# A change to a kernel

A Trainium2 kernel in Tile for eight cores. Each change is traced through the code before it is run; then its result is given, and at the end why.

## The inputs

From the reference program:

~~~python
D_MODEL = 1024
BATCH = 1
SEQ = 256
DEPTH = 2
A_HEADS = 4
A_DIM = 64
B_GROUPS = 4
B_GROUP_DIM = 128
B_CHUNK = 128
C_HEADS = 4
C_DIM = 128
C_IDX_HEADS = 8
C_IDX_DIM = 64
C_TOPK_MAX = 256
MEM_LEN = 256
M_HEADS = 4
M_DIM = 128
P_HEADS = 8
P_QDIM = 256
P_NKEYS = 128
P_EXPERTS = P_NKEYS * P_NKEYS
P_TOPK = 16
P_CHUNK = 128
REL_BUCKETS = 32
REL_MAX_DIST = 128
N_BIAS_HEADS = A_HEADS + C_HEADS
Q_BLOCK = 128
N_BRANCH = 3
EPS = 1e-6
BRANCH_W = 512
SPLITS = (
    A_HEADS * 2 * A_DIM,
    A_HEADS * 2 * A_DIM,
    A_HEADS * 2 * A_DIM,
    B_GROUPS * B_GROUP_DIM,
    B_GROUPS * B_GROUP_DIM,
    C_HEADS * C_DIM,
    C_DIM,
    C_DIM,
    C_IDX_HEADS * C_IDX_DIM,
    C_IDX_DIM,
    C_IDX_HEADS,
    N_BRANCH * D_MODEL,
)
D_IN = sum(SPLITS)
SPLIT_POINTS = tuple(int(v) for v in np.cumsum(SPLITS)[:-1])
kernel_name = "hybrid_diffattn_gmlp_dsa_peer"
_drawn_inputs = setup_float32
def setup_float32(seed: int = 0) -> dict:
    key = jax.random.key(0)
    ks = iter(jax.random.split(key, 48))
    L, D = DEPTH, D_MODEL
    nrm = lambda shape, s: jax.random.normal(next(ks), shape, jnp.float32) * s
    gain = lambda shape: 1.0 + 0.05 * jax.random.normal(next(ks), shape, jnp.float32)
    return {
        "x": nrm((BATCH, SEQ, D), 1.0),
        "mem": nrm((BATCH, MEM_LEN, D), 1.0),
        "rel_bias": nrm((REL_BUCKETS, N_BIAS_HEADS), 0.5),
        "norm_mix": gain((L, D)),
        "w_in": nrm((L, D, D_IN), D ** -0.5),
        "a_q_gain": gain((L, A_DIM)),
        "a_k_gain": gain((L, A_DIM)),
        "a_lq1": nrm((L, A_DIM), 0.1),
        "a_lk1": nrm((L, A_DIM), 0.1),
        "a_lq2": nrm((L, A_DIM), 0.1),
        "a_lk2": nrm((L, A_DIM), 0.1),
        "a_subln_gain": gain((L, 2 * A_DIM)),
        "b_v_gain": gain((L, B_GROUPS * B_GROUP_DIM)),
        "b_w_s": nrm((L, B_GROUPS, B_CHUNK, B_CHUNK), 0.5 * B_CHUNK ** -0.5),
        "b_b_s": 1.0 + nrm((L, B_GROUPS, B_CHUNK), 0.1),
        "c_q_gain": gain((L, C_DIM)),
        "c_k_gain": gain((L, C_DIM)),
        "w_br_a": nrm((L, BRANCH_W, D), BRANCH_W ** -0.5),
        "w_br_b": nrm((L, BRANCH_W, D), BRANCH_W ** -0.5),
        "w_br_c": nrm((L, BRANCH_W, D), BRANCH_W ** -0.5),
        "w_mix_out": nrm((L, D, D), D ** -0.5),
        "norm_mem": gain((L, D)),
        "norm_memsrc": gain((L, D)),
        "m_wq": nrm((L, D, M_HEADS * M_DIM), D ** -0.5),
        "m_wkv": nrm((L, D, 2 * M_HEADS * M_DIM), D ** -0.5),
        "m_q_gain": gain((L, M_DIM)),
        "m_k_gain": gain((L, M_DIM)),
        "m_wo": nrm((L, M_HEADS * M_DIM, D), (M_HEADS * M_DIM) ** -0.5),
        "norm_peer": gain((L, D)),
        "p_wq": nrm((L, D, P_HEADS * P_QDIM), D ** -0.5),
        "p_subkey1": nrm((L, P_NKEYS, P_QDIM // 2), (P_QDIM // 2) ** -0.5),
        "p_subkey2": nrm((L, P_NKEYS, P_QDIM // 2), (P_QDIM // 2) ** -0.5),
        "p_u": nrm((L, P_EXPERTS, D), D ** -0.5),
        "p_v": nrm((L, P_EXPERTS, D), P_HEADS ** -0.5),
    }
def setup_float32(seed=0):
    import zlib
    import numpy as np
    out = dict(_drawn_inputs(seed))
    spreads = {}
    factors = {}
    for name, (base, spread) in spreads.items():
        noise = np.random.default_rng([zlib.crc32(name.encode()), seed]).standard_normal(out[name].shape)
        drawn = base * np.exp(spread * noise) if base else spread * noise
        out[name] = jnp.asarray(drawn.astype(out[name].dtype))
    for name, factor in factors.items():
        out[name] = (out[name] * factor).astype(out[name].dtype)
    return out
def setup_inputs():
    return {k: jnp.asarray(v).astype(jnp.bfloat16) for k, v in setup_float32(0).items()}
~~~

## The kernel

This version passes the check below. Parts that the changes do not touch are left out, as marked.

~~~python
import math
import ml_dtypes
import numpy as np
import concourse.bass as bass
from concourse import mybir
ACT = mybir.ActivationFunctionType
OP = mybir.AluOpType
AX = mybir.AxisListType
BF = mybir.dt.bfloat16
FH = mybir.dt.float16
F32 = mybir.dt.float32
U32 = mybir.dt.uint32
G8 = [list(range(8))]
EPS = 1e-6
NEG = -1e30
ALL = ("core_a", "core_b", "hbm")
QUAD = ("core_a", "core_b")
OFF_QA, OFF_KA, OFF_VA, OFF_ZU, OFF_ZV, OFF_CQ = 0, 512, 1024, 1536, 2048, 2560
OFF_CK, OFF_GT = 3072, 3912
CX_CK, CX_CV, CX_IQ, CX_IK, CX_IW = 0, 128, 256, 768, 832
def input_shard_spec():
    return {
        "m_wq": (None, None, QUAD),
        "m_wo": (None, None, ALL),
        "w_br_a": (None, None, ALL),
        "w_br_b": (None, None, ALL),
        "w_br_c": (None, None, ALL),
        "w_mix_out": (None, None, ALL),
        "p_wq": (None, None, ALL),
        "p_u": (None, ALL, None),
        "p_v": (None, ALL, None),
        "b_w_s": (None, QUAD, None, None),
        "b_v_gain": (None, QUAD),
        "b_b_s": (None, QUAD, None),
    }
def bucket_table():
    d = np.arange(512) - 255
    dist = -d
    n = np.maximum(dist, 0)
    nf = np.maximum(n, 1).astype(np.float32)
    t = np.log(nf / np.float32(16)) / np.float32(math.log(128 / 16)) * np.float32(16)
    large = np.minimum(16 + t.astype(np.int32), 31)
    b = np.where(n < 16, n, large)
    oh = np.zeros((33, 640), np.float32)
    for m in range(512):
        if dist[m] < 0:
            oh[32, m] = 1
        else:
            oh[b[m], m] = 1
    oh[32, 512:] = 1
    return oh.astype(ml_dtypes.bfloat16)
class K:
    pass
def kernel(tc, ins, outs):
    nc = tc.nc
    out = outs[0]
    ins = {k: v[tuple(slice(None) for _ in v.shape)] for k, v in ins.items()}
    pid = nc.partition_id()
    hd = pid // 2
    blk = pid % 2
    def bits(a):
        return np.ascontiguousarray(a.astype(np.float16)).view(np.uint16).view(ml_dtypes.bfloat16)
    cid = np.eye(128)
    c_all = nc.inline_tensor(
        np.concatenate(
            [
                cid.astype(ml_dtypes.bfloat16),
                bits(cid),
                np.kron(np.eye(2), np.ones((64, 64)) / 64.0).astype(ml_dtypes.bfloat16),
                np.tril(np.ones((128, 128))).astype(ml_dtypes.bfloat16),
                bits(np.tile(np.arange(16), (128, 1))),
                bits(np.tile(np.repeat(np.arange(128), 4), (128, 1))),
            ],
            axis=1,
        ),
        name="c_all",
    )
    pos = np.arange(384)[None, :] - 128 > np.arange(128)[:, None]
    c_cm = nc.inline_tensor((pos * np.float32(NEG)).astype(ml_dtypes.bfloat16), name="c_cm")
    c_oh = nc.inline_tensor(bucket_table(), name="c_oh")
    from contextlib import ExitStack
    with ExitStack() as es:
        P = lambda name, bufs=1, **kw: es.enter_context(tc.tile_pool(name=name, bufs=bufs, **kw))
        cons = P("cons")
        wts = P("wts")
        act = P("act")
        psum = es.enter_context(tc.tile_pool(name="ps", bufs=1, space=bass.MemoryType.PSUM))
        dram = es.enter_context(tc.tile_pool(name="dr", bufs=1, space=bass.MemoryType.DRAM))
        cnt = [0]
        share = {}
        for t in ("XS", "XG", "tn_xn", "rl", "Mall", "XN", "gsA", "grA", "part", "fin", "gt", "Yall"):
            share[t] = ("A4", 4)
        for t in ("gel", "big8", "memT", "XM"):
            share[t] = ("B8", 2)
        for t in ("XQ", "Oall", "dgw", "gsB", "grB", "tn_junk"):
            share[t] = ("Q2", 4)
        for t in ("iqT", "tk_work", "a_p", "mg", "mg2", "mhk", "pqT", "cand", "pk_wk2", "eq", "sc1", "oh"):
            share[t] = ("W1", 6)
        for t in ("xb", "xf", "red", "xo", "mhq"):
            share[t] = ("H5", 1)
        def T(shape, dt, tag, bufs=1, pool=act):
            cnt[0] += 1
            tag, bufs = share.get(tag, (tag, bufs))
            return pool.tile(list(shape), dt, name=f"{tag}_{cnt[0]}", tag=tag, bufs=bufs)
        def PS(shape=(128, 512), dt=F32, tag="mm", bufs=6):
            cnt[0] += 1
            return psum.tile(list(shape), dt, name=f"{tag}{cnt[0]}", tag=tag, bufs=bufs)
        def PT(shape):
            return PS(shape, FH, "tr", 2)
        V, S, PL = nc.vector, nc.scalar, nc.gpsimd
        def dep(a, b, sync=False):
            tc.add_manual_dep(
                a.ins,
                b.ins.name,
                mybir.DependencyInfo(
                    mybir.DependencyClass.Sync if sync else mybir.DependencyClass.NoSync, mybir.DependencyReason.DATA
                ),
                reason="order",
            )
        tables = {"E": "natural_log_exp_and_others", "G": "gelu_and_others"}
        group = {ACT.Exp: "E", ACT.Ln: "E", ACT.Gelu: "G", ACT.Tanh: "G"}
        at = K()
        at.cur, at.load, at.users = "E", S.preload_act_table_set(tables["E"]), []
        def A(out_, in_, func, **kw):
            g = group[func]
            if g != at.cur:
                ld = S.preload_act_table_set(tables[g])
                for u in at.users:
                    dep(ld, u)
                if at.load is not None and not at.users:
                    dep(ld, at.load)
                at.cur, at.load, at.users = g, ld, []
            i = S.activation(out_, in_, func, **kw)
            dep(i, at.load)
            at.users.append(i)
            return i
        pe = K()
        pe.last, pe.gate, pe.strict = None, None, False
        def chain(i):
            if pe.gate is not None:
                dep(i, pe.gate)
                pe.gate = None
            if pe.strict and pe.last is not None:
                dep(i, pe.last)
            pe.last = i
            return i
        def mm(*a, **kw):
            i = nc.tensor.matmul(*a, **kw)
            return chain(i)
        def warm(k):
            ps = PS([128, 256], F32)
            for _ in range(k):
                i = nc.tensor.matmul(ps[:], idb, call[:, 528:784], start=True, stop=True)
                dep(i, pe.last)
                pe.last = pe.gate = i
        bulkq = []
        def bulk(out_, in_, lag=0, gate=None):
            i = nc.sync.dma_start(out=out_, in_=in_)
            if lag and len(bulkq) >= lag:
                dep(i, bulkq[-lag], True)
            if gate is not None:
                dep(i, gate, True)
            bulkq.append(i)
            return i
        x_sb = T([128, 2, 1024], BF, "big8", 1)
        xv = ins["x"][0].rearrange("(a p) d -> p a d", p=128)
        for a in range(2):
            nc.sync.dma_start(out=x_sb[:, a], in_=xv[:, a])
        call = cons.tile([128, 1040], BF, name="call")
        nc.scalar.dma_start(out=call[:], in_=c_all[:, :])
        idb, blk64, tril = call[:, 0:128], call[:, 256:384], call[:, 384:512]
        idh = call[:, 128:256].bitcast(FH)
        iota = call[:, 512:528].bitcast(FH)
        iota4 = call[:, 528:1040].bitcast(FH).rearrange("p (i t) -> p i t", t=4)
        idf = cons.tile([128, 128], F32, name="idf")
        V.tensor_copy(idf[:], idb)
        rows = cons.tile([16, 128], BF, name="rows")
        nc.scalar.dma_start(out=rows[:], in_=ins["norm_mix"].rearrange("l (k p) -> (l k) p", p=128))
        relb = cons.tile([33, 2], BF, name="relb")
        V.memset(relb[:], NEG)
        nc.scalar.dma_start(out=relb[0:32, 0:1], in_=ins["rel_bias"][:, bass.ds(hd, 1)])
        nc.scalar.dma_start(out=relb[0:32, 1:2], in_=ins["rel_bias"][:, bass.ds(hd + 4, 1)])
        oh = T([33, 384], BF, "sc1")
        nc.scalar.dma_start(out=oh[:], in_=c_oh[:, bass.ds(128 - blk * 128, 384)])
        xo_sb = T([128, 2, 128], BF, "xo", 1)
        nc.scalar.dma_start(out=xo_sb[:], in_=xv[:, :, bass.ds(pid * 128, 128)])
        cmask = cons.tile([128, 256], BF, name="cmask")
        nc.scalar.dma_start(out=cmask[:], in_=c_cm[:, bass.ds(128 - blk * 128, 256)])
        onesb = cons.tile([128, 128], BF, name="onesb")
        V.memset(onesb[:], 1.0)
        o128 = cons.tile([128, 128], BF, name="o128")
        V.memset(o128[:], 1.0 / 128)
        onesf = cons.tile([128, 128], F32, name="onesf")
        V.memset(onesf[:], 1.0)
        epst = cons.tile([128, 1], F32, name="epst")
        V.memset(epst[:], EPS)
        gT = cons.tile([128, 80], F32, name="gT")
        gcol = lambda j: gT[:, j:j + 2]
        g_cq, g_ck, g_mq, g_mk, g_sub, bscf, g_aq, g_ak = [gcol(64 + 2 * j) for j in range(8)]
        gallf = gT[:, 0:64].rearrange("p (i l k) -> p i l k", i=4, l=2)
        lam_init = [0.8 - 0.6 * math.exp(-0.3 * l) for l in range(2)]
        pg = PS([128, 16], BF, "tr", 2)
        nc.tensor.transpose(pg[:], rows[:], idb[0:16, 0:16])
        V.tensor_copy(gT[:, 0:16], pg[:])
        vgain = cons.tile([128, 2, 128], BF, name="vgain")
        lqk = T([128, 4, 2, 64], BF, "sc1")
        nlam = cons.tile([128, 2], F32, name="nlam")
        ws2 = cons.tile([128, 2, 128], BF, name="ws2")
        wsT2 = cons.tile([128, 2, 128], BF, name="wsT2")
        rows2 = cons.tile([64, 128], BF, name="rows2")
        def small_loads():
            q = nc.gpsimd
            for i, n in enumerate(("c_q_gain", "c_k_gain", "m_q_gain", "m_k_gain", "a_subln_gain")):
                q.dma_start(out=rows2[48 + 2 * i:50 + 2 * i, :], in_=ins[n])
            q.dma_start(out=rows2[58:60, :], in_=ins["b_b_s"][:, 0, :])
            for i, n in enumerate(("a_q_gain", "a_k_gain")):
# ... lines 217 to 224 left out
        def small_prep(afterV, afterP, afterQ):
# ... lines 226 to 241 left out
            lsum = cons.tile([128, 2, 2], F32, name="lsum")
            V.reduce_sum(lsum[:], lpr[:], axis=AX.X)
            lexp = cons.tile([128, 2, 2], F32, name="lexp")
            A(lexp[:], lsum[:], ACT.Exp)
            V.tensor_tensor(nlam[:], lexp[:, 1], lexp[:, 0], OP.subtract)
            for l in range(2):
                V.tensor_scalar_add(nlam[:, l:l + 1], nlam[:, l:l + 1], -lam_init[l])
        def transpose(dst, src, ident):
            i = nc.tensor.transpose(dst, src, ident)
            if pe.strict:
                chain(i)
        def load_mixer(l):
# ... lines 254 to 256 left out
            def heads(names, lag, gate=None):
                for n in names:
                    o = {"qa": OFF_QA, "ka": OFF_KA, "cq": OFF_CQ, "va": OFF_VA}[n]
                    w.h[n] = T([128, 8, 128], BF, "w_" + n, 1, wts)
                    bulk(w.h[n][:], win[:, :, bass.ds(hd * 128 + o, 128)], lag, gate)
            def part_a(lag, gate=None):
                w.cx = T([128, 8, 840], BF, "w_cx", 1, wts)
                m = 4 if l == 0 else 2
                for a in range(0, 8, m):
                    bulk(w.cx[:, a:a + m, 256:840], win[:, a:a + m, OFF_CK + 256:OFF_CK + 840], lag, gate)
                w.z = T([128, 8, 264], BF, "w_z", 1, wts)
                for a, o in enumerate((OFF_ZU, OFF_ZV)):
                    bulk(w.z[:, :, a * 128:a * 128 + 128], win[:, :, bass.ds(hd * 128 + o, 128)], lag, gate)
                w.ik2 = T([128, 8, 128], BF, "w_ik2", 1, wts)
            def copies(after=None):
                for d, c, m in ((w.z[:, :, 256:264], CX_IW, 8), (w.ik2[:, :, 0:64], CX_IK, 64), (w.ik2[:, :, 64:128], CX_IK, 64)):
                    i = V.tensor_copy(d, w.cx[:, :, c:c + m])
                    if after is not None:
                        dep(i, after)
            def part_b(lag, gate=None):
                heads(("qa", "ka", "cq"), lag, gate)
                bulk(w.cx[:, :, 0:256], win[:, :, OFF_CK:OFF_CK + 256], lag, gate)
                heads(("va",), lag, gate)
            def part_g(lag, gate=None):
                w.g = T([128, 3, 8, 128], BF, "w_g", 1, wts)
                for i in range(3):
                    bulk(w.g[:, i], win[:, :, bass.ds(pid * 128 + (OFF_GT + i * 1024), 128)], lag, gate)
            def part_c(lag, gate=None):
                w.br = T([128, 3, 4, 128], BF, "w_br", 1, wts)
                for i, n in enumerate(("w_br_a", "w_br_b", "w_br_c")):
                    bulk(w.br[:, i], ins[n][l].rearrange("(k p) n -> p k n", p=128), lag, gate)
                w.wo = T([128, 8, 128], BF, "w_wo", 1, wts)
                bulk(w.wo[:], ins["w_mix_out"][l].rearrange("(k p) n -> p k n", p=128), lag, gate)
            w.a, w.copies, w.b, w.g_, w.c = part_a, copies, part_b, part_g, part_c
            return w
        def load_mem(l, w, lag=0, gate=None):
            w.q = T([128, 8, 128], BF, "m_q", 1, wts)
            bulk(w.q[:], ins["m_wq"][l].rearrange("(k p) n -> p k n", p=128), lag, gate)
            w.o = T([128, 4, 128], BF, "m_o", 1, wts)
            bulk(w.o[:], ins["m_wo"][l].rearrange("(k p) n -> p k n", p=128), lag, gate)
        def load_kv(l, lag=0, gate=None):
            w = K()
            wkv = ins["m_wkv"][l].rearrange("(k p) n -> p k n", p=128)
            w.kv = T([128, 2, 8, 128], BF, "m_kv", 2, wts)
            for i in range(2):
                bulk(w.kv[:, i], wkv[:, :, bass.ds(hd * 128 + i * 512, 128)], lag, gate)
            return w
        def load_pq(l, w, lag=0, gate=None):
            w.q = T([128, 8, 256], BF, "p_q", 1, wts)
            bulk(w.q[:], ins["p_wq"][l].rearrange("(k p) n -> p k n", p=128), lag, gate)
            w.sk = T([128, 2, 128], BF, "p_sk", 1, wts)
            bulk(w.sk[:, 0], ins["p_subkey1"][l], lag, gate)
            bulk(w.sk[:, 1], ins["p_subkey2"][l], lag, gate)
        def load_u(l, w, lo, hi, lag=0, gate=None):
            uview = ins["p_u"][l].rearrange("(i j) d -> j i d", j=128)
            if lo == 0:
                w.ut = T([128, 16, 8, 128], BF, "p_ut", 1, wts)
                w.un = []
                w.done = 0
            for c in range(lo, hi):
                un = T([128, 2, 1024], BF, "p_v", 8, wts)
                for a in range(2):
                    bulk(un[:, a], uview[:, c * 2 + a, :], lag, gate)
                w.un.append(un)
        def ublocks(w, cnt):
            after = pe.last
            for i in range(w.done, w.done + cnt):
# ... lines 324 to 328 left out
                V.tensor_copy(w.ut[:, i, 0:5], pt[:, 0:5])
                S.copy(w.ut[:, i, 5:8], pt[:, 5:8])
                pe.gate = after = ti
            w.done += cnt
# ... lines 333 to 339 left out
        def load_v(l, w, lo, hi, lag=0, gate=None):
            vview = ins["p_v"][l].rearrange("(i j) d -> j i d", j=128)
            if lo == 0:
                w.v = []
            for c in range(lo, hi):
                vt = T([128, 2, 1024], BF, "p_v", 8, wts)
                bulk(vt[:], vview[:, c * 2:c * 2 + 2, :], lag, gate)
                w.v.append(vt)
        def rsq(dst, src, scale=1.0):
            A(dst, src, ACT.Ln, bias=epst[:], scale=scale)
            A(dst, dst, ACT.Exp, scale=-0.5)
        def bcast(dst_tag, src, dst, srcslice, **kw):
            with tc.collective(replica_groups=G8, shared_outs=[dst], sems=1) as cc:
                (recv,) = cc.sems
                inc = cc.remote_dma_broadcast_einops(dst, src, remote_sem=recv, **kw)
                cc.wait_inc(recv, inc, acquire=[dst])
        def token_norm(src):
            r = T([128, 2], F32, "tn_r", 2)
            junk = T([128, 1024], BF, "tn_junk", 1)
            for a in range(2):
                S.activation(junk[:], src[:, a], ACT.Square, accum_out=r[:, a:a + 1])
            rsq(r[:], r[:], 1.0 / 1024)
            xn = T([128, 2, 1024], FH, "tn_xn", 1)
            for a in range(2):
                V.tensor_scalar_mul(xn[:, a], src[:, a], r[:, a:a + 1])
            return xn, r
        def token_T(xn, tag, late=False):
            xt = T([128, 8, 256], FH, tag, 1)
            for a in range(2):
                pt = PT([128, 8, 128])
                for k in range(8):
                    transpose(pt[:, k], xn[:, a, k * 128:(k + 1) * 128], idh)
                (S.copy if late else V.tensor_copy)(xt[:, :, a * 128:(a + 1) * 128], pt[:])
            return xt
        def gain_mul(dst, src, gi, l, late=False, after=None):
            for k in range(8):
                if late or k >= 5:
                    i = S.activation(dst[:, k], src[:, k, 0:256], ACT.Copy, scale=gallf[:, gi, l, k:k + 1])
                    if after is not None:
                        dep(i, after)
                else:
                    V.tensor_scalar_mul(dst[:, k], src[:, k, 0:256], gallf[:, gi, l, k:k + 1])
        def acc8(ps, lhs, rhs, n=8):
            for k in range(n):
                mm(ps, lhs(k), rhs(k), start=(k == 0), stop=(k == n - 1))
# ... lines 385 to 393 left out
        xn0, r0 = token_norm(x_sb)
        xt0 = token_T(xn0, "XS")
        xT = T([128, 256], F32, "xT", 2)
        pt = PS([128, 2, 128], BF, "tr", 2)
# ... lines 398 to 400 left out
        def row_from_col(ps, col):
            for a in range(2):
                mm(ps[:, a * 128:(a + 1) * 128], col[:, a:a + 1].broadcast_to([128, 128]), idf[:], start=True, stop=True)
        def first_norm():
            n = K()
            n.xg = T([128, 8, 256], FH, "XG", 1)
            gain_mul(n.xg, xt0, 0, 0)
            n.rbc = T([128, 256], F32, "rbc", 1)
            V.memset(n.rbc[:], 1.0)
            n.rows = lambda: None
            n.src = None
            n.rcol = T([128, 2], F32, "rcol", 2)
            V.memset(n.rcol[:], 1.0)
# ... lines 414 to 418 left out
            n.s = T([128, 256], F32, "sbc", 2)
            S.copy(n.s[:], ps[:])
            return n
        def recv_norm(xs, gi, l, p):
# ... lines 423 to 432 left out
            V.tensor_scalar_mul(n.e2[:], ssq[:], EPS)
            n.src = (xs, gallf[:, gi, l])
            if gi == 0:
                own_block(n)
            if gi != 1:
                n.xg = T([128, 8, 256], FH, "XG", 1)
                gain_mul(n.xg, xs, gi, l)
            n.scol = T([128, 2], F32, "scol", 2)
            n.rbc = T([128, 256], FH if gi == 3 else F32, "rbc", 1)
            n.s = T([128, 256], F32, "sbc", 2)
            def rows():
                ps = PS([128, 256], F32)
                row_from_col(ps, n.rcol)
                at.users.append(S.copy(n.rbc[:], ps[:]))
                PL.tensor_tensor(n.s[:], p.s[:], n.rbc[:], OP.mult)
                PL.tensor_tensor(n.scol[:], p.scol[:], n.rcol[:], OP.mult)
            n.rows = rows
            return n
        def own_block(n):
            n.xq = T([128, 8, 128], FH, "XQ", 1)
            own = bass.ds(blk * 128, 128)
            if n.src is None:
                V.tensor_copy(n.xq[:], n.xg[:, :, own])
            else:
                xs, g = n.src
                for k in (6, 7):
                    S.activation(n.xq[:, k], xs[:, k, own], ACT.Copy, scale=g[:, k:k + 1])
# ... lines 460 to 464 left out
        def send_x(xnew, s, cnt=0, w=None):
            xs_l = T([128, 260], FH, "xsl", 1)
            sq = T([128, 256], BF, "xsq", 1)
            ps = PS([128, 2], F32)
            parts = (slice(0, 256),) if cnt else (slice(0, 128), slice(128, 256))
            for sl in parts:
                V.tensor_tensor(xs_l[:, sl], xnew[:, sl], s[:, sl], OP.mult)
# ... lines 472 to 474 left out
            V.tensor_copy(xs_l[:, 256:260].bitcast(F32), ps[:])
            dst = T([128, 8, 260], FH, "XS", 1)
            bcast("x", xs_l[:].bitcast(mybir.dt.uint16), dst[:].bitcast(mybir.dt.uint16), None, repeat="R p f -> S p R f")
            for _ in range(cnt):
                warm(3)
# ... lines 480 to 484 left out
        def head_norm(hq, ones, gcol, l, tag, n, nn=None):
# ... lines 486 to 488 left out
            if nn is not None:
                cols = [nn.e2o[:, 0:1]] + ([nn.e2[:, 0:1], nn.e2[:, 1:2]] if n == 384 else [])
                for j, c in enumerate(cols):
                    mm(ps[:, j * 128:(j + 1) * 128], c.broadcast_to([128, 128]), idf[:], start=(j == 0), stop=False, skip_group_check=True)
            mm(ps[:, 0:n], ones, sq[:, 0:n], start=(nn is None), stop=True, skip_group_check=True)
            rs = T([128, 384], F32, "hn_rs", 2)
            if nn is None:
                rsq(rs[:, 0:n], ps[:, 0:n])
            else:
                A(rs[:, 0:n], ps[:, 0:n], ACT.Ln)
                A(rs[:, 0:n], rs[:, 0:n], ACT.Exp, scale=-0.5)
# ... lines 500 to 505 left out
        def mem_kv(l, w):
            xm = xms[l]
            ps = PS([128, 256], F32)
            acc8(ps[:], lambda k: w.kv[:, 0, k], lambda k: xm[:, k])
            w.kT = head_norm(ps[:], o128[:], [(g_mk, 256)], l, f"mkT{l}", 256)
            w.vv = T([128, 2, 128], FH, f"mvv{l}", 1)
            ps = PS([128, 2, 128], F32)
            for a in range(2):
                acc8(ps[:, a], lambda k: xm[:, k, a * 128:(a + 1) * 128], lambda k: w.kv[:, 1, k])
            V.tensor_copy(w.vv[:], ps[:])
# ... lines 516 to 531 left out
        def mixer(l, n, w, xcur, fill):
            pe.strict = True
            if n.src is None:
                own_block(n)
            rcol, rown = n.rcol, n.rown
# ... lines 537 to 542 left out
            V.tensor_copy(iw[:], psz[:, 256:264])
            dgw = T([128, 8, 128], FH, "dgw", 1)
            dq = PL.tensor_tensor(dgw[:], idh.unsqueeze(1).broadcast_to([128, 8, 128]),
                             iw[:].unsqueeze(2).broadcast_to([128, 8, 128]), OP.mult)
            fill("n")
# ... lines 548 to 564 left out
            V.tensor_tensor(ikT[:], ps[:], rbc[:], OP.mult)
            rl = T([128, 8, 256], FH, "rl", 1)
            for q in range(2):
                for half in range(2):
                    pss = PS([128, 2, 256], F32)
                    for e in range(2):
                        mm(pss[:, e], iqT[half * 64:(half + 1) * 64, 2 * q + e], ikT[half * 64:(half + 1) * 64, :], start=True, stop=True)
                    dst = rl[:, 4 * q + half:4 * q + half + 3:2, :]
                    if half == 0:
                        m0 = V.tensor_scalar_max(dst, pss[:], 0.0)
                    else:
                        S.activation(dst, pss[:], ACT.Relu)
            if l == 0:
# ... lines 578 to 587 left out
            for j in range(8):
                mm(psc[:], dgw[:, j], rl[:, j], start=False, stop=(j == 7))
            work = T([128, 256], F32, "tk_work", 1)
            cur = psc
# ... lines 592 to 603 left out
            transpose(pt[:], yb[:], idh)
            S.copy(yab[:, 1], pt[:])
            cqk = head_norm(ps[:], o128[:], [(g_cq, 128), (g_ck, 256)], l, "cqk", 384, n)
            fill("k")
# ... lines 608 to 610 left out
            mx = T([128, 2], F32, "a_mx", 1)
            gt = T([128, 3, 256], F32, "gt", 1)
            def vval(a):
                ps = PS([128, 2, 128], F32)
                acc8(ps[:, 0], lambda k: xg[:, k, a * 128:(a + 1) * 128], lambda k: w.h["va"][:, k])
                acc8(ps[:, 1], lambda k: xg[:, k, a * 128:(a + 1) * 128], lambda k: w.cx[:, k, CX_CV:CX_CV + 128])
                S.activation(vv[:, a], ps[:], ACT.Copy, scale=rcol[:, a:a + 1])
            def gate(i):
                ps = PS([128, 256], F32)
                acc8(ps[:], lambda k: w.g[:, i, k], lambda k: xg[:, k])
                S.copy(gt[:, i], ps[:])
                PL.tensor_tensor(gt[:, i], gt[:, i], rbc[:], OP.mult)
            for m in range(2):
                psl = PS([128, 256], F32)
# ... lines 625 to 637 left out
            pdT = T([128, 4, 128], FH, "iqT", 1)
            S.copy(pdT[:], pt[:])
            gate(1)
            psm = PS([128, 2, 128], F32)
# ... lines 642 to 661 left out
            at.users.append(S.activation(yab[:, 0], pt[:], ACT.Copy, scale=g_sub[:, l:l + 1]))
            yab_all = T([128, 8, 2, 128], FH, "Yall", 1)
            bcast("y", yab[:].rearrange("p a b -> p (a b)"), yab_all[:].rearrange("p r a b -> p r (a b)"), None, repeat="R p f -> S p R f")
            pso = PS([128, 128], F32)
            for a in range(2):
                mm(pso[:], vv[:, a, 1], pT[:, a], start=(a == 0), stop=(a == 1))
            V.tensor_copy(yc[:], pso[:])
            yc_all = T([128, 8, 128], FH, "Oall", 1)
            bcast("c", yc[:], yc_all[:], None, repeat="R p f -> S p R f")
            fill("c")
            A(gt[:], gt[:], ACT.Tanh, scale=0.5)
            mg = [T([128, 256], F32, "mg") for _ in range(3)]
            for i in range(3):
                ps = PS([128, 256], F32)
                for h in range(4):
                    src = yab_all[:, 2 * h:2 * h + 2, i, :] if i < 2 else yc_all[:, 2 * h:2 * h + 2, :]
                    mm(ps[:], w.br[:, i, h], src, start=(h == 0), stop=(h == 3))
                V.scalar_tensor_tensor(mg[i][:], gt[:, i], 1.0, ps[:], OP.add, OP.mult)
                if i == 1:
                    V.tensor_tensor(mg[0][:], mg[0][:], mg[1][:], OP.add)
            mgh = T([128, 256], FH, "mgh", 1)
            V.tensor_tensor(mgh[:], mg[0][:], mg[2][:], OP.add)
            m_all = T([128, 8, 256], FH, "Mall", 1)
            bcast("m", mgh[:], m_all[:], None, repeat="R p f -> S p R f")
            fill("m")
            ps = PS([128, 256], F32)
            acc8(ps[:], lambda k: w.wo[:, k], lambda k: m_all[:, k])
            xnew = T([128, 256], F32, "xT", 2)
            V.scalar_tensor_tensor(xnew[:], ps[:], 0.5, xcur[:], OP.mult, OP.add)
            pe.strict = False
            return xnew
        def xattn(l, n, w, xcur, fill):
            own_block(n)
            ps = PS([128, 128], F32)
            acc8(ps[:], lambda k: w.q[:, k], lambda k: n.xq[:, k])
            qT = head_norm(ps[:], o128[:], [(g_mq, 128)], l, "mqT", 128, n)
            n.rows()
            psl = PS([128, 256], F32)
            mm(psl[:], qT[:, 0:128], w.kT[:, 0:256], start=True, stop=True)
            pT = softmax_T(psl[:], 256, lambda: fill("l"))
            pso = PS([128, 128], F32)
            for a in range(2):
                mm(pso[:], w.vv[:, a], pT[:, a], start=(a == 0), stop=(a == 1))
            oT = T([128, 128], FH, "m_oT", 1)
            V.tensor_copy(oT[:], pso[:])
            o_all = T([128, 8, 128], FH, "Oall", 1)
            bcast("o", oT[:], o_all[:], None, repeat="R p f -> S p R f")
            fill("o")
            ps = PS([128, 256], F32)
            for h in range(4):
                mm(ps[:], w.o[:, h], o_all[:, 2 * h:2 * h + 2, :], start=(h == 0), stop=(h == 3))
            xnew = T([128, 256], F32, "xT", 2)
            V.tensor_tensor(xnew[:], ps[:], xcur[:], OP.add)
            return xnew
        def peer(l, n, w, xcur, late=None, late_g=None, tail=None):
            pe.strict = True
            qT = T([128, 2, 256], FH, "pqT", 1)
            for sd in range(2):
                ps = PS([128, 256], F32)
                acc8(ps[:], lambda k: w.q[:, k, sd * 128:(sd + 1) * 128], lambda k: n.xg[:, k])
                at.users.append(S.copy(qT[:, sd], ps[:]))
                if sd == 0:
                    n.rows()
            xn = T([128, 8, 256], FH, "XN", 1)
            for e, lo, hi in ((V, 0, 4), (V, 4, 7), (PL, 7, 8)):
                e.tensor_tensor(xn[:, lo:hi], n.xg[:, lo:hi], n.rbc[:].unsqueeze(1).broadcast_to([128, hi - lo, 256]), OP.mult)
            pss = PS([128, 2, 2, 128], F32)
            for tt in range(2):
                for sd in range(2):
                    mm(pss[:, tt, sd], qT[:, sd, tt * 128:(tt + 1) * 128], w.skT[:, sd], start=True, stop=True)
            v16 = T([128, 2, 2, 16], F32, "v16", 1)
            i16 = T([128, 2, 2, 16], U32, "i16", 1)
            i16h = T([128, 2, 2, 16], FH, "i16h", 1)
            cs = T([128, 2, 16], F32, "cs", 1)
            ci = T([128, 2, 16], U32, "ci", 1)
            cij = T([128, 2, 2, 16], U32, "cij", 1)
            cijh = T([128, 2, 2, 16], FH, "cijh", 1)
            pay = T([128, 2, 3, 16], FH, "pay", 1)
            gx = T([128, 2, 16], F32, "gx", 1)
            gz = T([128, 2], F32, "gz", 1)
            gm = T([128, 2], F32, "gm", 1)
            rh = T([128, 2], F32, "rh", 1)
            V.tensor_scalar_mul(rh[:], n.rcol[:], 0.5)
            def gates(tt):
                A(gx[:, tt], cs[:, tt], ACT.Tanh, bias=gm[:, tt:tt + 1], scale=rh[:, tt:tt + 1])
                den = T([128, 16], F32, "gden", 2)
                V.tensor_scalar(den[:], gx[:, tt], -1.0, 1.0, OP.mult, OP.add)
                V.reciprocal(den[:], den[:])
                V.scalar_tensor_tensor(gx[:, tt], gx[:, tt], 1.0, den[:], OP.add, OP.mult)
                V.reduce_sum(gz[:, tt:tt + 1], gx[:, tt], axis=AX.X)
                V.reciprocal(gz[:, tt:tt + 1], gz[:, tt:tt + 1])
                V.tensor_scalar_mul(pay[:, tt, 2], gx[:, tt], gz[:, tt:tt + 1])
            def sides(tt):
                for sd in range(2):
                    wk = T([128, 128], F32, "pk_wk", 2)
                    src = pss[:, tt, sd]
                    V.max(out=v16[:, tt, sd, 0:8], in_=src)
                    V.max_index(out=i16[:, tt, sd, 0:8], in_max=v16[:, tt, sd, 0:8], in_values=src)
                    V.match_replace(out=wk[:], in_to_replace=v16[:, tt, sd, 0:8], in_values=src, imm_value=-3e38)
                    V.max(out=v16[:, tt, sd, 8:16], in_=wk[:])
                    V.max_index(out=i16[:, tt, sd, 8:16], in_max=v16[:, tt, sd, 8:16], in_values=wk[:])
                (PL if tt == 0 else V).tensor_copy(i16h[:, tt], i16[:, tt])
            def pairs(tt):
                cand = T([128, 16, 16], F32, "cand", 2)
                V.tensor_tensor(cand[:], v16[:, tt, 0].unsqueeze(2).broadcast_to([128, 16, 16]),
                                v16[:, tt, 1].unsqueeze(1).broadcast_to([128, 16, 16]), OP.add)
                cf = cand[:].rearrange("p a b -> p (a b)")
                wk = T([128, 256], F32, "pk_wk2", 2)
                V.max(out=cs[:, tt, 0:8], in_=cf)
                V.max_index(out=ci[:, tt, 0:8], in_max=cs[:, tt, 0:8], in_values=cf)
                V.match_replace(out=wk[:], in_to_replace=cs[:, tt, 0:8], in_values=cf, imm_value=-3e38)
                V.max(out=cs[:, tt, 8:16], in_=wk[:])
                V.max_index(out=ci[:, tt, 8:16], in_max=cs[:, tt, 8:16], in_values=wk[:])
                V.scalar_tensor_tensor(gm[:, tt:tt + 1], cs[:, tt, 0:1], -1.0, rh[:, tt:tt + 1], OP.mult, OP.mult)
            def coords(tt):
                V.tensor_single_scalar(cij[:, tt, 0], ci[:, tt], 4, OP.logical_shift_right)
                V.tensor_single_scalar(cij[:, tt, 1], ci[:, tt], 15, OP.bitwise_and)
                V.tensor_copy(cijh[:, tt], cij[:, tt])
                gates(tt)
                with nc.allow_low_precision(reason="expert coordinates below 128 are exact"):
                    eq = T([128, 2, 16, 16], FH, "eq", 2)
                    io = iota.unsqueeze(1).unsqueeze(1).broadcast_to([128, 2, 16, 16])
                    V.tensor_tensor(eq[:], io, cijh[:, tt].unsqueeze(3).broadcast_to([128, 2, 16, 16]), OP.is_equal)
                    V.tensor_tensor(eq[:], eq[:], i16h[:, tt].unsqueeze(2).broadcast_to([128, 2, 16, 16]), OP.mult)
                    V.reduce_sum(pay[:, tt, 0:2], eq[:], axis=AX.X)
            gel = T([128, 16, 256], FH, "gel", 1)
            Es = []
            def send_e(tt):
                pt = PT([16, 3, 128])
                for c in range(3):
                    transpose(pt[:, c], pay[:, tt, c], idh)
                payT = T([16, 3, 128], FH, "payT", 2)
                S.copy(payT[:], pt[:])
                E = T([128, 3, 16], FH, "E", 2)
                bcast("e", payT[:], E[:], None, rearrange="R k c (S t) -> S (R k) c t")
                Es.append(E)
            hold = K()
            def up(i2, e):
                if e == 0:
                    hold.ps = PS([128, 2, 256], F32)
                acc8(hold.ps[:, e], lambda k: w.ut[:, 2 * i2 + e, k], lambda k: xn[:, k])
                if e == 1:
                    hold.act = A(gel[:, 2 * i2:2 * i2 + 2], hold.ps[:], ACT.Gelu)
            gsA = T([128, 8, 16, 16], FH, "gsA", 1)
            grA = T([128, 8, 16, 16], FH, "grA", 1)
            gsB = [T([128, 8, 8, 16], FH, "gsB", 1) for _ in range(2)]
            grB = [T([128, 8, 8, 16], FH, "grB", 1) for _ in range(2)]
            pat = dict(rearrange="R p S f -> S p R f")
            fl = lambda t: t[:].rearrange("p s i t -> p s (i t)")
            def dense(tt, q):
                ps = PS([128, 4, 128], F32)
                tq = q * 4
                ev = Es[tt][:, :, tq:tq + 4]
                o1 = T([128, 128, 4], FH, "oh")
                V.tensor_tensor(o1[:], iota4, ev[:, 0].unsqueeze(1).broadcast_to([128, 128, 4]), OP.is_equal)
                V.tensor_tensor(o1[:], o1[:], ev[:, 2].unsqueeze(1).broadcast_to([128, 128, 4]), OP.mult)
                o2 = T([128, 128, 4], FH, "oh")
                hold.oh = V.tensor_tensor(o2[:], iota4, ev[:, 1].unsqueeze(1).broadcast_to([128, 128, 4]), OP.is_equal)
                for t4 in range(4):
                    mm(ps[:, t4], o2[:, :, t4], o1[:, :, t4], start=True, stop=True)
                src = ps[:].rearrange("p t (s i) -> p s i t", s=8)
                if tt == 0:
                    S.copy(gsA[:, :, :, tq:tq + 4], src)
                else:
                    for hf in range(2):
                        S.copy(gsB[hf][:, :, :, tq:tq + 4], src[:, :, hf * 8:hf * 8 + 8, :])
            reds = []
            def down(tt, at_i):
                sl = slice(tt * 128, tt * 128 + 128)
                po = [PS([128, 4, 128], F32) for _ in range(2)]
                for i in range(16):
                    at_i(i)
                    wv = T([128, 128], FH, "wv", 6)
                    gr = grA[:, :, i, :] if tt == 0 else grB[i // 8][:, :, i % 8, :]
                    V.tensor_tensor(wv[:].rearrange("p (r t) -> p r t", r=8), gel[:, i, sl].rearrange("p (r t) -> p r t", r=8), gr, OP.mult)
                    for d in range(8):
                        mm(po[d // 4][:, d % 4], w.v[i // 2][:, i % 2, d * 128:(d + 1) * 128], wv[:], start=(i == 0 and d % 4 == 0), stop=(i == 15), skip_group_check=True)
                part = T([128, 8, 128], FH, "part", 1)
                V.tensor_copy(part[:, 0:4], po[0][:])
                S.copy(part[:, 4:8], po[1][:])
                red = T([128, 128], FH, "red2", 2)
                with tc.collective(replica_groups=G8, shared_outs=[red[:]], shared_ins=[part[:]], sems=1) as cc:
                    (recv,) = cc.sems
                    inc = cc.remote_dma_broadcast_einops(red[:], part[:], remote_sem=recv, reduce="R p S f -> S p f", op=OP.add)
                    cc.wait_inc(recv, inc, acquire=[red[:]], acquire_for_writing=[part[:]])
                reds.append(red)
            sides(0)
            pairs(0)
            coords(0)
            sides(1)
            pairs(1)
            coords(1)
            for i2 in range(4):
                up(i2, 0)
                up(i2, 1)
            up(4, 0)
            send_e(0)
            up(4, 1)
            up(5, 0)
            up(5, 1)
            up(6, 0)
            up(6, 1)
            send_e(1)
            dense(0, 0)
            up(7, 0)
            dense(0, 1)
            up(7, 1)
            dense(0, 2)
            warm(4)
            dense(0, 3)
            bcast("gA", fl(gsA), fl(grA), None, **pat)
            for q in range(4):
                warm(4)
                dense(1, q)
            for hf in range(2):
                bcast("gB", fl(gsB[hf]), fl(grB[hf]), None, **pat)
            warm(4)
            def mid1(i):
                if i == 0 and late_g:
                    late_g(hold.act, hold.oh)
                if i == 10 and tail:
                    tail(0, reds[0])
            down(0, lambda i: None)
            down(1, mid1)
            if tail:
                tail(1, reds[1])
                return None
            if late:
                late()
            pe.strict = False
            xnew = T([128, 256], F32, "xT", 2)
            for tt in range(2):
                sl = slice(tt * 128, tt * 128 + 128)
                V.tensor_tensor(xnew[:, sl], reds[tt][:], xcur[:, sl], OP.add)
            return xnew
        def filler(w, plan):
            def f(at_):
                if plan.get(at_):
                    ublocks(w, plan[at_])
            return f
        n = first_norm()
        wm.copies()
        bias = []
        for i in range(2):
            rl = cons.tile([33, 128], BF, name=f"relr{i}")
            V.tensor_copy(rl[:], relb[:, i:i + 1].broadcast_to([33, 128]))
            ps = PS([128, 384], F32)
            mm(ps[:], rl[:], oh[:], start=True, stop=True)
            fr = T([128, 384], BF, "sc1")
            V.tensor_copy(fr[:], ps[:])
            dr = dram.tile([128 * 384], BF, name=f"skew{i}")
            nc.gpsimd.dma_start(out=dr.rearrange("(p c) -> p c", c=384), in_=fr[:])
            b = cons.tile([128, 256], BF, name=f"bias{i}")
            nc.gpsimd.dma_start(out=b[:], in_=dr[127:127 + 128 * 383].rearrange("(p c) -> p c", c=383)[:, 0:256])
            bias.append(b)
        wp = K()
        load_u(0, wp, 0, 3, 2)
        load_mem(0, wxs[0], 3)
        load_u(0, wp, 3, 8, 2)
        load_pq(0, wp, 3)
        xms = []
        def early(at_):
            if at_ == "n":
                xms.append(None)
                xms.append(token_norm(mem_sb)[0])
            if at_ == "k":
                xms[1] = token_T(xms[1], "memT", True)
                xms[0] = T([128, 8, 256], FH, "XM", 1)
                for k in range(8):
                    PL.tensor_tensor(xms[0][:, k], xms[1][:, k], gallf[:, 2, 0, k:k + 1].broadcast_to([128, 256]), OP.mult)
            if at_ == "c":
                mem_kv(0, wxs[0])
        def late_gain(after, after_v):
            gain_mul(xms[1], xms[1], 2, 1, True, after)
            wm.copies(after_v)
        def late_kv():
            mem_kv(1, wxs[1])
            warm(10)
        f0 = filler(wp, {"m": 4})
        xc = mixer(0, n, wm, xT, lambda a: (f0(a), early(a)))
        xf_res = []
        def last(tt, red):
            xb = T([128, 128], BF, f"xb{tt}", 1)
            V.tensor_tensor(xb[:], red[:], xf_res[0][:, tt * 128:tt * 128 + 128], OP.add)
            pt = PS([128, 128], BF, "tr", 2)
            transpose(pt[:], xb[:], idb)
            xf = T([128, 128], BF, f"xf{tt}", 1)
            V.tensor_copy(xf[:], pt[:])
            fin = T([128, 8, 128], BF, "fin", 1)
            bcast("f", xf[:], fin[:], None, repeat="R p f -> S p R f")
            nc.sync.dma_start(out=out[0].rearrange("(a p) (r d) -> p a r d", p=128, r=8)[:, tt], in_=fin[:])
        for l in range(2):
            wx = wxs[l]
            xs = send_x(xc, n.s, 4, wp)
            n = recv_norm(xs, 1, l, n)
            if l == 0:
                wm = load_mixer(1)
                wm.a(1, n.ready)
            xc = xattn(l, n, wx, xc, filler(wp, {"l": 1, "o": 4 if l == 0 else 3}))
            xf_res[:] = [xc]
            xs = send_x(xc, n.s, 16 - wp.done, wp)
            n = recv_norm(xs, 3, l, n)
            load_v(l, wp, 0, 8, 2, n.ready)
            if l == 0:
                wxs.append(load_kv(1, 1))
                wm.b(1)
                wm.g_(1)
            xc = peer(l, n, wp, xc, late_kv if l == 0 else None, late_gain if l == 0 else None, last if l == 1 else None)
            wp = K()
            if l == 0:
                xs = send_x(xc, n.s)
                n = recv_norm(xs, 0, 1, n)
                wm.c(3, n.ready)
                load_u(1, wp, 0, 8, 3)
                load_mem(1, wxs[1], 3)
                load_pq(1, wp, 3)
                xc = mixer(1, n, wm, xc, filler(wp, {"c": 2, "m": 4}))
~~~

## The check

Each version is built for the chip and then run in the instruction-level simulator with its race detector on. The run must end, and the outputs must be finite and agree with the reference within bounds. A version can fail by a data race, a semaphore race, a deadlock, NaN or inf, wrong values, a read of memory that it has not written, or a refusal by the build. The simulator fills memory that was never written with NaN and refuses most reads of bytes that still belong to an earlier tile. Tile gives a tile its slot at its first write; tiles of one tag take their slots in the order in which the code first writes them, while other ready work may be reordered; a deadlock over slots is found when the kernel is built.

## Change 1, to the kernel above

~~~diff
--- before.py
+++ after.py
@@ -88,12 +88,12 @@
         dram = es.enter_context(tc.tile_pool(name="dr", bufs=1, space=bass.MemoryType.DRAM))
         cnt = [0]
         share = {}
-        for t in ("XS", "XG", "tn_xn", "rl", "Mall", "XN", "gsA", "grA", "part", "fin", "gt", "Yall"):
-            share[t] = ("A4", 4)
+        for t in ("XS", "XG", "tn_xn", "rl", "Mall", "XN", "gsA", "grA", "gsB", "grB", "part", "fin", "gt", "Yall"):
+            share[t] = ("A4", 5)
         for t in ("gel", "big8", "memT", "XM"):
             share[t] = ("B8", 2)
-        for t in ("XQ", "Oall", "dgw", "gsB", "grB", "tn_junk"):
-            share[t] = ("Q2", 4)
+        for t in ("XQ", "Oall", "dgw", "tn_junk"):
+            share[t] = ("Q2", 2)
         for t in ("iqT", "tk_work", "a_p", "mg", "mg2", "mhk", "pqT", "cand", "pk_wk2", "eq", "sc1", "oh"):
             share[t] = ("W1", 6)
         for t in ("xb", "xf", "red", "xo", "mhq"):
@@ -804,8 +804,8 @@
                     hold.act = A(gel[:, 2 * i2:2 * i2 + 2], hold.ps[:], ACT.Gelu)
             gsA = T([128, 8, 16, 16], FH, "gsA", 1)
             grA = T([128, 8, 16, 16], FH, "grA", 1)
-            gsB = [T([128, 8, 8, 16], FH, "gsB", 1) for _ in range(2)]
-            grB = [T([128, 8, 8, 16], FH, "grB", 1) for _ in range(2)]
+            gsB = T([128, 8, 16, 16], FH, "gsB", 1)
+            grB = T([128, 8, 16, 16], FH, "grB", 1)
             pat = dict(rearrange="R p S f -> S p R f")
             fl = lambda t: t[:].rearrange("p s i t -> p s (i t)")
             def dense(tt, q):
@@ -820,11 +820,7 @@
                 for t4 in range(4):
                     mm(ps[:, t4], o2[:, :, t4], o1[:, :, t4], start=True, stop=True)
                 src = ps[:].rearrange("p t (s i) -> p s i t", s=8)
-                if tt == 0:
-                    S.copy(gsA[:, :, :, tq:tq + 4], src)
-                else:
-                    for hf in range(2):
-                        S.copy(gsB[hf][:, :, :, tq:tq + 4], src[:, :, hf * 8:hf * 8 + 8, :])
+                hold.act = S.copy((gsB if tt else gsA)[:, :, :, tq:tq + 4], src)
             reds = []
             def down(tt, at_i):
                 sl = slice(tt * 128, tt * 128 + 128)
@@ -832,7 +828,7 @@
                 for i in range(16):
                     at_i(i)
                     wv = T([128, 128], FH, "wv", 6)
-                    gr = grA[:, :, i, :] if tt == 0 else grB[i // 8][:, :, i % 8, :]
+                    gr = (grB if tt else grA)[:, :, i, :]
                     V.tensor_tensor(wv[:].rearrange("p (r t) -> p r t", r=8), gel[:, i, sl].rearrange("p (r t) -> p r t", r=8), gr, OP.mult)
                     for d in range(8):
                         mm(po[d // 4][:, d % 4], w.v[i // 2][:, i % 2, d * 128:(d + 1) * 128], wv[:], start=(i == 0 and d % 4 == 0), stop=(i == 15), skip_group_check=True)
@@ -873,8 +869,7 @@
             for q in range(4):
                 warm(4)
                 dense(1, q)
-            for hf in range(2):
-                bcast("gB", fl(gsB[hf]), fl(grB[hf]), None, **pat)
+            bcast("gB", fl(gsB), fl(grB), None, **pat)
             warm(4)
             def mid1(i):
                 if i == 0 and late_g:
~~~

### Trace

1. The diff, hunk by hunk.
- Pool tags: `gsB` and `grB` move from `Q2` to `A4`. `A4` goes from 4 to 5 slots, and `Q2` from 4 to 2, keeping `XQ`, `Oall`, `dgw`, `tn_junk`.
- Allocation: two half tiles `[128, 8, 8, 16]` each for `gsB` and `grB` become one `[128, 8, 16, 16]` each.
- `dense`: one `S.copy` into `gsA` or `gsB`, its handle stored in `hold.act`.
- `down`: `gr` indexes `grA` or `grB` with `i` directly.
- Broadcast: two `gB` collectives become one.

2. Space. The largest `A4` tile is `XS`, 8*260*2 = 4160 bytes per partition. `gsB` is now 8*16*16*2 = 4096, so the slot size does not grow. `Q2` slots are 2048 bytes. Before: 4*4160 + 4*2048 = 24832. After: 5*4160 + 2*2048 = 24896. Growth is 64 bytes per partition. The total cannot be formed from the printed lines, so nothing follows from it.

3. `dense` indices. `src = ps[:].rearrange("p t (s i) -> p s i t", s=8)` is `[128, 8, 16, 4]`. For q = 0 the destination is `gsB[:, :, :, 0:4]`, for q = 2 it is 8:12, and for q = 3 it is 12:16, each `[128, 8, 16, 4]`. Four trips fill all 16 t. The copy is ScalarE reading PSUM and writing SBUF fp16, which is allowed. No byte of `gsB` is left unwritten before the broadcast.

4. `down` indices. `grB[:, :, i, :]` is `[128, 8, 16]` for i = 0, 7 and 15. The old index `grB[i // 8][:, :, i % 8, :]` gave the same i, since half `hf` held `hf * 8:hf * 8 + 8`. Values agree. `wv` keeps its shape.

5. The broadcast. `bcast("gB", fl(gsB), fl(grB), None, **pat)` has the form of the `gA` call. Its semaphore comes from its own `tc.collective(..., sems=1)`, and `cc.wait_inc(recv, inc, acquire=[dst])` covers the whole of `grB`. The removed second collective takes its own wait with it. Each read of `grB` in `down(1, ...)` follows that acquire. No semaphore suspicion remains.

6. `hold.act`. Its consumer is `late_g(hold.act, hold.oh)` at i = 0 of `down(1)`. The last value is now the copy of `dense(1, 3)`, earlier in code than `late_gain`. `dep(i, after)` therefore points backwards, with both ends on ScalarE. It makes no cycle.

7. `A4` in `peer`, five slots. First writes in code order are XS, XG, XN, gsA, grA, gsB, grB, part, part. XS to grA can hold slots 0 to 4. `gsB` needs XS dead, and its reads are in `recv_norm` (partly left out). `grB` needs XG dead, which the three `XN` multiplies give. The first `part` needs XN dead (after the `up` matmuls) or gsA dead (after its send). No release there waits on a later tile of the tag. With `fin` in layer 1, `part` and gs slots are dead too. `A4` closes inside `peer`.

8. `Q2` with two slots. Is there any time with three live tiles? `xattn` writes `XQ` and later `Oall`: two. The layer 0 mixer does more. The first `token_norm(x_sb)` has finished with its `tn_junk`. Then `own_block(n)` writes `XQ`, and `PL.tensor_tensor(dgw[:], ...)` writes `dgw`. Right after comes `fill("n")`, which calls `early("n")`: `xms.append(token_norm(mem_sb)[0])`. That allocates a second `tn_junk` in `Q2`. Its first write, the Square activation, needs `XQ` or `dgw` released. The old tag had four slots, so it never waited.

9. Is that wait harmless? Other ready work may go ahead, so what hangs on this Square must be found. Its `accum_out` gives `r`, then `rsq(r)`, then `V.tensor_scalar_mul(xn[:, a], ...)`, the first write of `tn_xn`. `tn_xn` is in `A4`. The next `A4` tile written in the code is `rl`, by `V.tensor_scalar_max(dst, pss[:], 0.0)` and the Relu. Tiles of one tag are first written in code order, so `rl` waits for `tn_xn`, hence for `tn_junk`. An extra free `A4` slot does not lift that order.

10. Release of `dgw`. Its readers are `mm(psc[:], dgw[:, j], rl[:, j], ...)`, j = 0 to 7, and j = 0 already reads `rl`. So `dgw` cannot be released before `rl` is written. Through `dgw` the ring closes: tn_junk, dgw release, rl, tn_xn, tn_junk. Only an early release of `XQ` can break it.

11. Release of `XQ`. Its mixer readers are in left-out lines. The printed part still bounds one likely reader. `cqk = head_norm(ps[:], o128[:], [(g_cq, 128), (g_ck, 256)], l, "cqk", 384, n)` takes 384 columns: 128 for the query, the width of the own block, and 256 for the key. The `ps` before it in print is the 256-wide one in `V.tensor_tensor(ikT[:], ps[:], rbc[:], OP.mult)`. So the 384-wide `ps` is made after `ikT`, in one of two gaps: the one before the `dgw` loop or the one after `work` is allocated.

12. Which gap decides. `pe.strict = True`, and `chain` adds `dep(i, pe.last)`, so matmuls run in code order. If the query projection lies in the second gap, it follows the `dgw` matmuls, and `XQ` is held until `rl` exists; the ring is then complete. If it lies in the first gap, before the `dgw` loop, it needs no `rl`, and with four `pss` tiles, `psc` and `ps` the six `mm` slots could just suffice. `XQ` might then be freed in time, provided no other query projection reads it later. The lines are left out and the point stays open. The printed order does show that `XQ` must outlive the score projections, leaving a narrow escape.

13. Correction to any view that `fill("k")` is the deciding point. Its transposes need `tn_xn`, but `dgw` would already be free there if `rl` were not held. The `A4` order of `tn_xn` before `rl` makes the blockage, ahead of `fill("k")`.

14. Rest of `Q2`. `Oall` for `yc_all` comes after `dgw` and `tn_junk` have had their last reads. The layer 1 mixer has no `early`, so only `XQ`, `dgw` and `Oall` occur, the last after the scores. These close.

15. Weighing. Data movement, indices, broadcast and the `A4` slots in `peer` hold up. The one fault met first is the two-slot `Q2` in the layer 0 mixer, with `XQ` and `dgw` held while `tn_junk` blocks `tn_xn` and so `rl`. It rests on the last read of `XQ` following the `dgw` matmuls, which is probable but not printed. The forecast is a slot deadlock found when the kernel is built.

Verdict before the run: it deadlocks (chance of passing: 36 in 100).

### Result

The version deadlocked.

~~~text
concourse.bass_interp.DeadlockException: Deadlock detected!
Tile Q2_58_335 (needed by I-336, InstActivation from kernel.py::360) is waiting for a slot of tag 'Q2' of pool 'act' (bufs=2); all of that tag's slots are held by Q2_49_313, Q2_56_332.
If the tiles on a line above must be live at the same time, raise bufs= for their tag or give some of them another tag.
Core 0, ins I-337, InstActivation from kernel.py::360 deadlocked waiting for instruction I-336, InstActivation from kernel.py::360 to complete in instruction I-337
Core 0, ins I-338, InstActivation from kernel.py::133 deadlocked waiting for instruction I-337, InstActivation from kernel.py::360 to complete in instruction I-338
Core 0, ins I-338, InstActivation from kernel.py::133 deadlocked waiting for instruction I-336, InstActivation from kernel.py::360 to complete in instruction I-338
Core 0, ins I-339, InstActivation from kernel.py::133 deadlocked waiting for instruction I-338, InstActivation from kernel.py::133 to complete in instruction I-339
Core 0, ins I-341, InstTensorScalarPtr from kernel.py::364 deadlocked waiting for instruction I-339, InstActivation from kernel.py::133 to complete in instruction I-341
Core 0, ins I-341, InstTensorScalarPtr from kernel.py::364 deadlocked waiting for instruction I-336, InstActivation from kernel.py::360 to complete in instruction I-341
Core 0, ins I-342, InstTensorScalarPtr from kernel.py::364 deadlocked waiting for instruction I-337, InstActivation from kernel.py::360 to complete in instruction I-342
Core 0, ins I-342, InstTensorScalarPtr from kernel.py::364 
~~~

## Trying a fix

Steps 8 to 12 found it. `Q2_58_335`, needed by I-336, is the second `tn_junk`; `Q2_49_313` and `Q2_56_332` are likely `XQ` and `dgw`. I-341 waits on I-336. The message is cut. `tn_junk` needs a slot whose release never waits on `rl`; `A4` gives one without more space.

~~~diff
--- before.py
+++ after.py
@@ -89,9 +89,9 @@
         cnt = [0]
         share = {}
-        for t in ("XS", "XG", "tn_xn", "rl", "Mall", "XN", "gsA", "grA", "gsB", "grB", "part", "fin", "gt", "Yall"):
+        for t in ("XS", "XG", "tn_xn", "tn_junk", "rl", "Mall", "XN", "gsA", "grA", "gsB", "grB", "part", "fin", "gt", "Yall"):
             share[t] = ("A4", 5)
         for t in ("gel", "big8", "memT", "XM"):
             share[t] = ("B8", 2)
-        for t in ("XQ", "Oall", "dgw", "tn_junk"):
+        for t in ("XQ", "Oall", "dgw"):
             share[t] = ("Q2", 2)
         for t in ("iqT", "tk_work", "a_p", "mg", "mg2", "mhk", "pqT", "cand", "pk_wk2", "eq", "sc1", "oh"):
~~~

In `A4` the tiles run junk, `tn_xn`, `XS`, `XG`, junk, `tn_xn`, `rl`. The second junk takes the fifth slot, and its release needs only the two Squares, so `tn_xn` and `rl` follow. `Q2` then holds at most `XQ` with `dgw`, or one of them with `Oall`. Junk is 2048 bytes in a 4160-byte slot, so the pool keeps its size. The risks are the unprinted space total, left-out readers of `XQ` and a fault in the merged broadcast; a pass is likely. Chance of passing: 85 in 100.

The patched version passed the check.

The run confirms the patch for the check: the merged broadcast and both slot counts stay, and `A4` now takes `tn_junk` as well. It cures the fault, though it was not run on a chip. The Squares are now ordered within `A4`, the second behind the first write of `XG`. That `Q2` holds no third tile rests partly on left-out lines about `XQ`. `Q2` with three slots would be another place, at 2048 bytes more, untested.

## Why change 1 failed

The deciding rule is the stated one: a tile takes its slot at its first write, and tiles of one tag are first written in code order. A wait for a slot can therefore close a ring through a second tag, here from `Q2` through the `A4` order of `tn_xn` before `rl`. The printed message stops before `rl`, so that leg of the ring is read from the code; the message shows the Square waiting for `Q2` and the first write of `tn_xn` waiting for the Square. In the starting kernel, four `Q2` slots covered `XQ`, `dgw` and `tn_junk` together, so the Square never waited.

On a chip. The build stops while the instructions are being ordered, so no program exists and nothing reaches a chip.

The trace in hindsight. The forecast was right. Steps 8 to 10 decided it, and they hold: the second `tn_junk` meets two live tiles in `Q2`, and the order inside `A4` keeps `dgw` held.

Steps 11 and 12 rested on left-out lines for the last reader of `XQ`. The numbers in the tile names settle the holders: `token_norm` makes `tn_r` and then `tn_junk`, number 58, so number 56 is `dgw`, made just before `fill("n")`; the only printed `Q2` tile between the first `tn_junk` and `dgw` is `XQ`, number 49. The run settles that no holder was freed in time; it does not show which left-out line reads `XQ` last. The pass of the patched version, with five `A4` slots and two `Q2` slots kept, bears out steps 3 to 5 and 7 on the rest of the change.

Step 2 could not form the space total. The patched version keeps the same slot counts and sizes and was built, so the growth of 64 bytes per partition fits.

To carry over. When a change lowers the slot count of a shared tag, count every tile live at each first write, including tiles made inside callbacks such as `fill("n")`, and check whether the holders' last readers wait, by any path, on the blocked write. The path may run through the order of another tag, as here.
